# A change to a kernel

A Trainium2 kernel in raw Bass. Each change is traced through the code before it is run; then its result is given, and at the end why.

## The inputs

From the reference program:

~~~python
D_MODEL = 1024
BATCH = 1
SEQ = 256
DEPTH = 2
CHUNK = 64
HEAD_DIM = 64
ROT_DIM = HEAD_DIM // 4
ROPE_THETA = 500000.0
N_HEADS_A = 6
N_HEADS_B = 5
N_HEADS_C = 5
WIDTH_A = N_HEADS_A * HEAD_DIM
WIDTH_B = N_HEADS_B * HEAD_DIM
WIDTH_C = N_HEADS_C * HEAD_DIM
MIX_WIDTH = WIDTH_A + WIDTH_B + WIDTH_C
IDX_HEADS = 8
IDX_DIM = 64
TOPK_MAX = 256
PREV_CHUNKS = 8
BAND = (PREV_CHUNKS + 1) * CHUNK
REL_CLIP = 128
Q_BLOCK = 128
N_BRANCH = 3
FFN_HIDDEN = -(-8 * D_MODEL // (3 * 256)) * 256
RMS_EPS = 1e-6
FORGET_BIAS_LO = 2.0
FORGET_BIAS_HI = 6.0
SPLIT_SIZES = (WIDTH_A, WIDTH_A, WIDTH_A, IDX_HEADS * IDX_DIM, IDX_DIM, IDX_HEADS,
               3 * WIDTH_B, 3 * WIDTH_C, N_HEADS_C, N_BRANCH * D_MODEL)
IN_WIDTH = sum(SPLIT_SIZES)
N_MIXERS = 2
MOBA_HEADS = 16
MOBA_BLOCK = 256
MOBA_TOPK = 3
MOBA_Q_CHUNK = 32
DIL_GROUPS = ((128, 1), (512, 4), (2048, 16))
DIL_HEADS_PER_GROUP = 4
DIL_HEADS = DIL_HEADS_PER_GROUP * len(DIL_GROUPS)
DIL_BLOCK = 128
def setup_inputs(seed=0):
    out = dict(first_inputs(seed))
    for name, value in second_inputs(seed + 1).items():
        if name != "x":
            out[name + "_2"] = value
    return out
def setup_inputs(seed=0):
    import zlib
    import numpy as np
    out = dict(_drawn_inputs(seed))
    spreads = {}
    factors = {'ada_b': 3.32, 'norm1_g': 3.155}
    for name, (base, spread) in spreads.items():
        noise = np.random.default_rng([zlib.crc32(name.encode()), seed]).standard_normal(out[name].shape)
        drawn = base * np.exp(spread * noise) if base else spread * noise
        out[name] = __import__('jax').numpy.asarray(drawn.astype(out[name].dtype))
    for name, factor in factors.items():
        out[name] = (out[name] * factor).astype(out[name].dtype)
    return out
~~~

## The kernel

This version passes the check below. Parts that the changes do not touch are left out, as marked.

~~~python
from contextlib import ExitStack
import numpy as np
import concourse.bass as bass
from concourse import mybir
F32 = mybir.dt.float32
F32R = mybir.dt.float32r
I32 = mybir.dt.int32
ALU = mybir.AluOpType
ACT = mybir.ActivationFunctionType
AX_X = mybir.AxisListType.X
P = 128
S = 256
NT = S // P
D = 1024
KT = D // P
CW = 512
DEPTH = 2
DH = 64
CHUNK = 64
HA, HB, HC, HI = 6, 5, 5, 8
FFN = 2816
DFF = 4096
REL = 128
# ... lines 24 to 27 left out
RMS_EPS, LN_EPS = 1e-6, 1e-5
# ... lines 29 to 42 left out
PROJ_W = GATE + 1
IN_W = GATE + 3 * D
N_PROJ = -(-PROJ_W // CW)
N_GATE = 3 * D // CW
PROJ_SRC = (0, QB, QB + 5 * DH, QB + 10 * DH, QB + 15 * DH, QB + 20 * DH, QB + 25 * DH, FC, PROJ_W)
PROJ_DST = (0, QB, KB, VB, QC, KC, VC, FC)
def proj_pieces(j):
    out = []
    for a, b, d in zip(PROJ_SRC, PROJ_SRC[1:], PROJ_DST):
        lo, hi = max(a, j * CW), min(b, (j + 1) * CW)
        if lo >= hi:
            continue
        d += lo - a
        if out and out[-1][1] + out[-1][2] == d:
            out[-1][2] += hi - lo
        else:
# ... lines 59 to 64 stand in the diff
SPLIT = 4
def constants():
    p = np.arange(P)[:, None]
    k = np.arange(S)[None, :]
    d = P + p - k
    parts = [("ident", np.eye(P)), ("ones", np.ones((P, P)))]
    parts += [("causal", np.where(d >= 0, 0.0, NEG))]
# ... lines 72 to 75 left out
    parts.append(("inv", np.tile(inv.astype(np.float32)[None], (P, 1))))
# ... lines 77 to 81 left out
    parts.append(("eps", np.tile(np.array([[RMS_EPS, LN_EPS]]), (P, 1))))
    for g, (window, dil) in enumerate(DIL):
        parts.append((f"dil{g}", np.where((d >= 0) & (d <= window) & (d % dil == 0), 0.0, NEG)))
    at, cols = {}, 0
    for name, a in parts:
        at[name] = (cols, cols + a.shape[1])
        cols += a.shape[1]
    return np.concatenate([a for _, a in parts], 1).astype(np.float32), at
class Signal:
    def __init__(self, sem, name, book):
        self.sem, self.name, self.known, self.new = sem, name, book[0], book[1]
        self.count = 0
    def mark(self, event):
        self.count += 1
        self.new[self.name, event] = self.count
        return 1
    def at(self, event):
        return self.known[self.name, event] if self.known else 1
def plan():
    chunks, stream = [], []
    count = {"w": 0, "ada": 0, "vec": 0}
    pair = [0]
    def chunk(key, src, row0, ktiles, col0, ncols, steps=None):
        c = dict(key=key, kind="gemm", pair=pair[0] % 2, ncols=ncols, units=[])
        pair[0] += 1
        for k0 in range(0, ktiles, UNIT_K):
            n = min(UNIT_K, ktiles - k0)
            u = dict(kind="w", index=count["w"], n=n, ncols=ncols, src=(src, row0 + k0 * P, n, col0, ncols))
            u["tiles"] = [[(k0 + i, i)] for i in range(n)] if steps is None else steps[k0 // UNIT_K]
            count["w"] += 1
            c["units"].append(u)
        chunks.append(c)
        return c
    def vec(name, src, col0, ncols=CW):
# ... lines 116 to 118 left out
    def ada(l, c):
        units = []
        for i in range(KT // UNIT_K):
            units.append(dict(kind="ada", index=count["ada"], l=l, c=c, i=i))
            count["ada"] += 1
        return dict(key=("ada", l, c), kind="ada", units=units)
    def ada_vecs(l, c):
        vs = [vec(("ada_b", l, c), ("ada_b", l), c * CW)]
        if c in (2, 3):
            vs.append(vec(("norm1_g", l, c - 2), ("norm1_g", l), (c - 2) * CW))
        if c in (8, 9):
            vs.append(vec(("norm2_g", l, c - 8), ("norm2_g", l), (c - 8) * CW))
        return vs
    def put(c, vec_args=None):
        stream.extend(c["units"][:-1])
        if vec_args:
            stream.append(vec(*vec_args))
        stream.append(c["units"][-1])
    def phase(parts, adas, summed=True, lead=0, tail=0):
        units = [(l, c, n) for l, c in adas for n in range(KT // UNIT_K)]
        made = {}
        total = sum(-(-args[3] // UNIT_K) for _, args in parts) - lead - tail
        seen = sent = 0
        for vec_args, args in parts:
            done = []
            c = chunk(*args)
            for n, u in enumerate(c["units"]):
                if vec_args and n == len(c["units"]) - 1:
                    stream.append(vec(*vec_args))
                stream.append(u)
                seen += 1
                while sent * total < (seen - lead) * len(units) and sent < len(units):
                    l, a, i = units[sent]
                    if i == 0:
                        made[l, a] = ada(l, a)
                    last_ = i == KT // UNIT_K - 1
                    if last_ and summed:
                        stream.extend(ada_vecs(l, a))
                    stream.append(made[l, a]["units"][i])
                    if last_:
                        done.append(made[l, a])
                    sent += 1
            if summed:
                chunks.extend(done)
        return list(made.values())
    for c in (2, 3, 0):
        a = ada(0, c)
        chunks.append(a)
        stream.extend(a["units"])
        stream.extend(ada_vecs(0, c))
    last_shift = ada(0, 1)
    chunks.append(last_shift)
    for l in range(DEPTH):
        start = len(stream)
        parts = []
# ... lines 174 to 205 stand in the diff
        heads = (MOBA_H, DIL_H)[i]
        w = 3 * heads * DH
        for j in range(-(-w // CW)):
            n = min(CW, w - j * CW)
            put(chunk(("qkv", i, j), (("moba_w_qkv", "dil_w_qkv")[i],), 0, KT, j * CW, n))
        for cc in range(2):
            put(chunk(("wo", i, cc), (("moba_w_o", "dil_w_o")[i],), 0, heads * DH // P, cc * CW, CW))
# ... lines 213 to 215 left out
        for cc in range(2):
# ... lines 217 to 220 left out
    for kind in ("ada", "w"):
# ... lines 222 to 224 left out
    for c in chunks:
        place = c["pair"] if c["kind"] == "gemm" else ("ada", c["key"][2] % 2)
# ... lines 227 to 229 left out
def heads_one():
    out = [dict(kind="I", h=h, q=QI + h * DH, k=KI) for h in range(HI)]
    out += [dict(kind="B", h=h, q=QB + h * DH, k=KB + h * DH, v=VB + h * DH, o=(HA + h) * DH) for h in range(HB)]
    out += [dict(kind="C", h=h, q=QC + h * DH, k=KC + h * DH, v=VC + h * DH, o=(HA + HB + h) * DH) for h in range(HC)]
    out += [dict(kind="A", h=h, q=QA + h * DH, k=KA + h * DH, v=VA + h * DH, o=h * DH) for h in range(HA)]
    return out
def heads_two(i):
    n = (MOBA_H, DIL_H)[i]
    kind = "MD"[i]
    return [dict(kind=kind, h=h, q=h * DH, k=(n + h) * DH, v=(2 * n + h) * DH, o=h * DH) for h in range(n)]
def build(nc, dram, out, cat, book):
    with ExitStack() as ctx:
        program(nc, ctx, dram, out, cat, book)
def program(nc, ctx, dram, out, cat, book):
    chunks, stream = plan()
# ... lines 245 to 253 stand in the diff
        size = int(np.prod(shape[1:])) * 4
        offset = plan_at[0] if at is None else at
        if at is None:
            plan_at[0] += -(-size // 32) * 32
        top.append(offset + size)
        t = nc.alloc_sbuf_tensor_at(name, list(shape), dt, offset=offset)
        return t, offset
    X, _ = place("x_rows", [P, NT, D])
    O, _ = place("o_rows", [P, NT, D])
    HT, _ = place("turned", [P, KT + 1, 2, S], F32R)
    RAW, _ = place("raw_units", [P, NR, UNIT_K, CW])
    HI_, _ = place("hi_units", [P, NH, UNIT_K, CW], F32R)
# ... lines 266 to 272 stand in the diff
    one_end = union + max(FFN // P * 2 * S * 4 + 2 * NT * CW * 4, NT * (PROJ_W + 3 * D) * 4)
    MOD, mod_at = place("mod_rows", [P, 6 * D], at=-(-one_end // 64) * 64)
    free_at = [mod_at]
    def in_mod(name, shape):
        t, at = place(name, shape, at=free_at[0])
        free_at[0] = at + -(-int(np.prod(shape[1:])) * 4 // 32) * 32
        assert free_at[0] <= mod_at + 2 * D * 4
# ... lines 280 to 285 left out
    QKV, _ = place("qkv_rows", [P, NT, 3 * D], at=union)
    RTMP, _ = place("rotary_tmp", [P, 2, CW], at=union + DFF // P * 2 * S * 4)
    QKV_END = union + NT * 3 * D * 4
    QKT2, _ = place("qk_turned_2", [P, 3, 2 * S], at=QKV_END)
# ... lines 290 to 298 stand in the diff
    SMALL, _ = place("small", [P, 420])
    SQ = SM[:, :, :].rearrange("p a b -> p (a b)")[:, 0:NT * CW].rearrange("p (t n) -> p t n", t=NT)
    POS, _ = place("positions_int", [P, NT], I32)
    RB, _ = place("rel_rows", [DEPTH * HB, 2 * REL + 1], at=cm_at)
    RE, _ = place("rel_extended", [DEPTH * HB, 3 * P], at=cm_at + 2048)
    assert max(top) <= nc.sbuf_usable_end, (max(top), nc.sbuf_usable_end)
    scratch = nc.dram_tensor("rel_scratch", [DEPTH * HB, 3 * P], F32)
# ... lines 306 to 313 left out
    COND, CT = small(KT), small(KT)
# ... lines 315 to 320 left out
    BANK = [ctx.enter_context(nc.psum_tensor(f"bank{i}", [P, CW], F32)) for i in range(8)]
    SB_ = (4, 5)
# ... lines 323 to 325 left out
    def score_bank(pipe, h):
        return BANK[pipe["sb"][h // 2 % len(pipe["sb"])][h % 2]]
    N_SM = 3
    GATE_STEP = 2
    def sem(name):
        return ctx.enter_context(nc.semaphore(name))
# ... lines 332 to 337 stand in the diff
    bias_in = [sem(f"bias_in{h}") for h in range(HB)]
    hi_ready = signal("hi_ready")
    lo_ready = signal("lo_ready")
    unit_used = signal("unit_used")
    ada_used = signal("ada_used")
    vec_used = signal("vec_used")
    product = signal("product")
    drained = signal("drained")
# ... lines 346 to 348 left out
    rows = signal("rows")
# ... lines 350 to 353 left out
    masked = signal("masked")
# ... lines 355 to 357 left out
    headed = signal("headed")
# ... lines 359 to 361 left out
    act_chain = signal("act_chain")
    def tile_rows(src):
        name, *ix = src
        a = dram[name]
# ... lines 366 to 371 stand in the diff
        return VEC[:, v["index"] % NV, 0:v["ncols"]]
    vectors = [i for i in stream if i["kind"] == "vec"]
    def freed_by(vec):
        what, *ix = vec["name"]
        if what in ("norm1_g", "norm2_g"):
            return drained, ("ada", ix[0], ix[1] + (2 if what == "norm1_g" else 8))
        if what in ("ada_b", "b_in", "b_gate"):
            return drained, ({"ada_b": "ada", "b_in": "proj", "b_gate": "gate"}[what], *ix)
# ... lines 380 to 382 left out
    def _(sp):
        sp.dma_start(COND, dram["c"].rearrange("b (p k) -> (b p) k", p=P)).then_inc(c_in, 16)
        sp.dma_start(CON[:, :], dram["constants"][:, 0:n_const]).then_inc(const_in, 16)
        ada_seen = 0
        for item in stream:
            if item["kind"] == "vec":
                n = item["index"]
                if n >= NV:
                    signal_, event = freed_by(vectors[n - NV])
                    sp.wait_ge(signal_.sem, signal_.at(event))
                (name, *ix), col0, ncols = item["src"]
                a = dram[name]
                row = (a[ix[0]:ix[0] + 1, :] if ix else a.rearrange("(a n) -> a n", a=1))[:, col0:col0 + ncols]
                sp.dma_start(VEC[:, n % NV, 0:ncols], row.to_broadcast([P, ncols])).then_inc(vec_in[n % NV], 16)
# ... lines 397 to 412 stand in the diff
                key = item["index"]
                if key == dil_at:
                    sp.wait_ge(masked.sem, masked.at((DEPTH - 1, HI + HB + HC - 1)))
                    a0, b0 = cat["dil0"][0], cat["dil2"][1]
                    sp.dma_start(DILM[:, :, :], dram["constants"][:, a0:b0].rearrange("p (g k) -> p g k", g=3)).then_inc(dil_in, 16)
                sp.dma_start(RAW[:, item["slot"], 0:n, 0:ncols], a).then_inc(raw_in[item["slot"]], 16)
        for t in range(NT):
            if t == 0:
                sp.wait_ge(rows.sem, rows.at(("h", ("end2", 1), 0, 1)))
            else:
                sp.wait_ge(vec_used.sem, vec_used.at(("ln_mlp_b", 1, 1)))
            sp.dma_start(out[0, t * P:(t + 1) * P, :], X[:, t, :]).then_inc(out_in, 16)
        sp.wait_ge(out_in, 16 * NT)
    @block.gpsimd
    def _(pool):
# ... lines 428 to 435 stand in the diff
        def pair_free(c):
            if c["before"][0] == "mi":
                pe.wait_ge(act_side.sem, act_side.at(("relu", *c["before"][1:])))
            else:
                pe.wait_ge(drained.sem, drained.at(c["before"]))
        def unit(c, i, A, tiles=range(NT)):
# ... lines 442 to 452 stand in the diff
                        ins = pe.matmul(BANK[2 * c["pair"] + t][:, 0:w], xs[:, part, :], W[:, s, b, 0:w],
                                        start=(i == 0 and m == 0 and q == 0),
                                        stop=(i == len(c["units"]) - 1 and m == len(nt) - 1 and q == 2))
            if tiles[-1] == NT - 1:
                ins.then_inc(unit_used.sem, unit_used.mark(u["index"]))
            elif i == len(c["units"]) - 1:
                ins.then_inc(product.sem, product.mark(("first tile", c["key"])))
# ... lines 460 to 467 left out
        def turn_tile(tag, src, n, ready):
# ... lines 469 to 476 left out
            ins.then_inc(turned.sem, turned.mark((tag, "tile", n)))
# ... lines 478 to 490 left out
        def ada_sum(c):
            _, l, n = c["key"]
            if c["before"] is not None:
                pair_free(c)
            pe.wait_ge(ada_used.sem, ada_used.at(c["units"][-1]["index"]))
            pe.matmul(BANK[SB_[n % 2]][:, :], con("ones"), MOD[:, n * CW:(n + 1) * CW],
                      start=True, stop=True).then_inc(product.sem, product.mark(c["key"]))
        def gemms(A, n=None, until=None):
# ... lines 499 to 505 left out
        def turn(tag, src, groups, n, ready, ntiles=KT):
# ... lines 507 to 515 left out
            ins.then_inc(turned.sem, turned.mark((tag, g)))
        def sums():
            while todo and todo[0]["kind"] == "ada":
                ada_sum(todo.pop(0))
        def turn_and_start(tag, src, ready, A, ntiles=KT, turned_before=0, between=None):
# ... lines 521 to 530 left out
        def wide(tag, n, name):
            c = todo.pop(0)
            last = n - 1
            width = (FFN - last * CW if name == "ffo" else CW) // P
            for i in range(len(c["units"])):
                if i == 2 * last - 2:
# ... lines 537 to 542 stand in the diff
            for k in range(len(heads) + pipe["weigh"]):
                h = k - pipe["score"]
                if 0 <= h < len(heads) and h % 2 == 0:
                    pe.wait_ge(qk_turned.sem, qk_turned.at((tag, h // 2)))
                    last = h + 1 - 2 * len(pipe["sb"])
                    if last >= 0:
# ... lines 549 to 555 stand in the diff
                        rows_ = slice(n * DH, (n + 1) * DH)
                        pe.matmul(score_bank(pipe, h + n)[:, 0:S], pipe["qk"][rows_, slot, P:S], kk[rows_, :], start=True, stop=True)
                    for n in range(2):
                        rows_ = slice(n * DH, (n + 1) * DH)
                        pe.matmul(score_bank(pipe, h + n)[:, S:S + P], pipe["qk"][rows_, slot, 0:P], kk[rows_, 0:P], start=True, stop=True)\
                            .then_inc(scored.sem, scored.mark((tag, h + n)))
                if k < len(heads) and k % 2 == 0:
# ... lines 563 to 567 left out
                    for what, at in (("q", 0), ("k", S))[:2 if with_k else 1]:
                        for t in range(NT):
                            cols = KEY2[:, t, :] if one[what] == two[what] else src[:, t, one[what]:one[what] + 2 * DH]
                            ins = pe.transpose(BANK[TQ][:, at + t * P:at + (t + 1) * P], cols, con("ident"))
                    ins.then_inc(qk_in_psum.sem, qk_in_psum.mark((tag, k // 2)))
                n_tp = len(pipe["tp"])
                h = k - pipe["weigh"]
                if real(h):
# ... lines 576 to 581 left out
                    pe.matmul(bank[:, 448:512], pt[:, 2 * P:3 * P], src[:, 1, v:v + DH], start=False, stop=True)\
                        .then_inc(headed.sem, headed.mark((tag, h)))
                weave(k)
                h = k - pipe["turn"]
                if real(h):
# ... lines 587 to 592 left out
                    ins.then_inc(p_in_psum.sem, p_in_psum.mark((tag, h)))
# ... lines 594 to 596 left out
        for l in range(DEPTH):
# ... lines 598 to 603 left out
            pe.wait_ge(drained.sem, drained.at(("proj", l, N_PROJ - 1)))
            def weave(k, l=l):
                if 3 <= k < 3 + HC + 1:
                    forget_products(l, k - 3)
                if k >= GATE_STEP and todo[0]["key"][0:2] == ("gate", l):
                    c = todo[0]
                    unit(c, (k - GATE_STEP) % 4, HT)
                    if (k - GATE_STEP) % 4 == 3:
                        todo.pop(0)
            def forget_products(l, c):
                if c == 0:
                    pe.wait_ge(rows.sem, rows.at(("logf", l)))
# ... lines 616 to 618 left out
                    pe.matmul(BANK[TP][:, HC:2 * HC], con("tri")[:, P:S], lf[:, 1, :], start=False, stop=True)\
                        .then_inc(forget.sem, forget.mark((l, "cols")))
                    return
                pe.wait_ge(rows.sem, rows.at(("logf_wide", l, c - 1)))
                pe.matmul(BANK[TP][:, 0:S], LB[:, 0, :], con("tri")[:, P:3 * P], start=True, stop=False)
                pe.matmul(BANK[TP][:, 0:S], LB[:, 1, :], con("tri")[:, 0:S], start=False, stop=True)\
                    .then_inc(forget.sem, forget.mark((l, c - 1)))
# ... lines 626 to 637 left out
            pe.wait_ge(rows.sem, rows.at(("halves", l)))
# ... lines 639 to 705 left out
    def _(act):
# ... lines 707 to 714 left out
                    act.wait_ge(unit_used.sem, unit_used.at(u["index"] - NH))
                act.activation(HI_[:, s, 0:n, 0:w], RAW[:, u["slot"], 0:n, 0:w], ACT.Copy)\
                    .then_inc(hi_ready.sem, hi_ready.mark(u["index"]))
                done[0] += 1
        def prep_chunk(key, ahead=NH):
            prep(last_unit[key] + 1 + ahead)
        def turn_hi(tag, A, ntiles=KT, order=None, part=slice(None)):
            for m, g in list(enumerate(order or range(-(-ntiles // 2))))[part]:
                n = min(2, ntiles - 2 * g)
                act.wait_ge(turned.sem, turned.at((tag, g)))
                act.activation(A[:, 2 * g:2 * g + n, 0, :], BANK[(TQ, TP)[m % 2]][:, 0:n * S].rearrange("p (k s) -> p k s", k=n),
                               ACT.Copy).then_inc(turned_hi.sem, turned_hi.mark((tag, g)))
        def turn_hi_ffn(tag, j, n):
            for t in range(NT):
                act.wait_ge(turned.sem, turned.at((tag, j, t)))
                act.activation(AT[:, 4 * j:4 * j + n, 0, t * P:(t + 1) * P], BANK[(TQ, TP)[t]][:, 0:n * P].rearrange("p (k s) -> p k s", k=n),
                               ACT.Copy).then_inc(turned_hi.sem, turned_hi.mark((tag, j, t)))
        def turn_hi_tile(tag, A, n):
            t, half = n // 2, n % 2
            act.wait_ge(turned.sem, turned.at((tag, "tile", n)))
            act.activation(A[:, 4 * half:4 * half + 4, 0, t * P:(t + 1) * P],
                           BANK[(TQ, TP)[n % 2]][:, :].rearrange("p (k s) -> p k s", k=4), ACT.Copy)\
                .then_inc(turned_hi.sem, turned_hi.mark((tag, "tile", n)))
        def squares(tag, half, event, tiles=range(NT)):
# ... lines 739 to 745 left out
            ins.then_inc(act_side.sem, act_side.mark(("squares", tag, half) if len(tiles) == NT else ("squares", tag, half, *tiles)))
        def bring_root_table(tag):
            act.activation(NMR[:, 0:1], con("eps")[:, 0:1], ACT.Sqrt).then_inc(act_chain.sem, act_chain.mark(("table", tag)))
        def root(tag, dst, src, eps, scale):
            act.wait_ge(rows.sem, rows.at(("var", tag)))
            act.activation(dst, src, ACT.Sqrt, scale=scale, bias=con("eps")[:, eps:eps + 1])\
                .then_inc(act_side.sem, act_side.mark(("root", tag)))
# ... lines 753 to 767 left out
        def attention(tag, heads, weave, pipe):
            for k in range(len(heads) + pipe["score"]):
                weave(k)
                if k < len(heads) and k % 2 == 0:
                    hd, p = heads[k], k // 2
                    bank = BANK[TQ]
                    slot = pipe["qk"][:, p % pipe["n_qk"], :]
# ... lines 775 to 777 left out
                    if hd["kind"] == "I":
                        if hd["h"] == 0:
                            act.activation(KIT[:, :], bank[:, S:2 * S], ACT.Copy)\
                                .then_inc(act_chain.sem, act_chain.mark(("kit", tag)))
                        act.activation(slot[:, 0:S], bank[:, 0:S], ACT.Copy)\
                            .then_inc(qk_turned.sem, qk_turned.mark((tag, p)))
                    else:
                        act.activation(slot, bank[:, :], ACT.Copy)\
                            .then_inc(qk_turned.sem, qk_turned.mark((tag, p)))
                h = k - pipe["score"]
                if h >= 0 and heads[h]["kind"] == "I":
                    act.wait_ge(scored.sem, scored.at((tag, h)))
                    if h >= N_SM:
                        act.wait_ge(masked.sem, masked.at((tag, h - N_SM)))
                    act.activation(SM[:, h % N_SM, :], score_bank(pipe, h)[:, 0:3 * P], ACT.Relu)\
                        .then_inc(exped.sem, exped.mark((tag, h)))
                elif h >= 0:
                    act.wait_ge(masked.sem, masked.at((tag, h)))
# ... lines 796 to 798 left out
                    act.activation(SM[:, h % N_SM, 0:S], SM[:, h % N_SM, 0:S], ACT.Exp, bias=NM[:, m + 1:m + 2],
                                   accum_out=RS[:, m + 1:m + 2]).then_inc(exped.sem, exped.mark((tag, h)))
        def bias_rows(l):
            for h in range(HB):
                rel = bass.AP(scratch, (l * HB + h) * 3 * P, [[1, P], [1, S]])
                act.dma_start(MB[:, h, :], rel).then_inc(bias_in[h], 16)
# ... lines 805 to 808 left out
        act.activation(CT, COND, ACT.Tanh, scale=0.5).then_inc(act_side.sem, act_side.mark("cond"))
        for what, dst in (("sin", SIN), ("cos", COS)):
            act.wait_ge(rows.sem, rows.at(what))
            act.activation(dst, dst, ACT.Sin).then_inc(act_side.sem, act_side.mark(what))
        act.wait_ge(rows.sem, rows.at("rel"))
# ... lines 814 to 820 left out
        for l in range(DEPTH):
            if l == 0:
                turn_hi(("n1", l), HT, part=slice(0, 2))
                prep(3)
                turn_hi(("n1", l), HT, part=slice(2, 4))
                prep(NH)
                act.wait_ge(scratch_in, 16)
# ... lines 828 to 833 stand in the diff
                act.activation(GATES[:, :, j * CW:(j + 1) * CW], GATES[:, :, j * CW:(j + 1) * CW], ACT.Tanh, scale=0.5)\
                    .then_inc(act_side.sem, act_side.mark(("gate", l, j)))
            def weave(k, l=l):
                if k == 1:
                    act.wait_ge(rows.sem, rows.at(("nabs", l)))
                    act.activation(ZE, ZA, ACT.Exp).then_inc(act_side.sem, act_side.mark(("ze", l)))
                if k == 2:
                    act.wait_ge(rows.sem, rows.at(("zu", l)))
                    act.activation(ZL, ZU, ACT.Ln).then_inc(act_side.sem, act_side.mark(("zl", l)))
                prep(first + min(max(k - GATE_STEP, 0) + 1, 4 * N_GATE) + 3)
                if k >= 6 + GATE_STEP and (k - 6 - GATE_STEP) % 4 == 0:
                    gate_tanh((k - 6 - GATE_STEP) // 4)
            attention(l, heads_one(), weave, ONE)
# ... lines 847 to 855 stand in the diff
                    prep_chunk(("branch", l, cc, b), 3)
                    if (cc, b) == (1, "C"):
                        turn_hi(("y", l), AT, part=slice(0, 2))
            turn_hi(("y", l), AT, part=slice(2, 4))
            prep_chunk(("wout", l, 0))
            squares(("n2", l), 0, (rows, ("x", ("mid1", l), 0)))
            across_norm(("wout", l, 1), ("n2", l), ("mid1", l), ("n2", l))
            n_ff = -(-FFN // CW)
            for j in range(n_ff):
# ... lines 865 to 867 left out
                for t in range(NT):
                    if j >= 2:
                        act.wait_ge(drained.sem, drained.at(("ffu", l, j - 2)))
                    ins = act.activation(TG[:, j % 2, t, 0:n], banks[t][:, 0:n], ACT.Tanh, scale=0.5)
                ins.then_inc(act_side.sem, act_side.mark(("tg", l, j)))
# ... lines 873 to 875 left out
            first = by_key[("ffo", l, 0)]["units"][0]["index"]
# ... lines 877 to 882 left out
        for i in range(2):
# ... lines 884 to 887 left out
            if i == 1:
                act.wait_ge(rows.sem, rows.at("group_max"))
                act.activation(NM[:, 0:3 * 4 * NT], MX[:, 0:3 * 4 * NT], ACT.Exp)\
                    .then_inc(act_side.sem, act_side.mark("group_exp"))
# ... lines 892 to 894 left out
            for j in range(DFF // CW):
                prep_chunk(("mi", i, j))
                banks = product_ready(act, ("mi", i, j))
                if j >= 2:
                    act.wait_ge(rows.sem, rows.at(("a2", i, j - 2)))
                for t in range(NT):
                    ins = act.activation(RT[:, j % 2, t, :], banks[t][:, :], ACT.Relu)
                ins.then_inc(act_side.sem, act_side.mark(("relu", i, j)))
                if j:
                    turn_hi_ffn(("a2", i), j - 1, CW // P)
            first = by_key[("mo", i, 0)]["units"][0]["index"]
# ... lines 906 to 910 left out
    def _(dve):
        v = nc.vector
        step = [0]
        def link(ins):
            step[0] += 1
            ins.then_inc(chain.sem, chain.mark(step[0]))
            dve.wait_ge(chain.sem, step[0])
        def tell(ins, signal_, event):
            ins.then_inc(signal_.sem, signal_.mark(event))
# ... lines 920 to 922 left out
        pos_in_stream = {}
# ... lines 924 to 926 left out
        ada_units = [(n, i) for n, i in enumerate(ring) if i["kind"] == "ada"]
        ada_done = [0]
        ada_pending = []
        ada_order = [c["key"] for c in chunks if c["kind"] == "ada"]
        ada_drained = []
        def may_begin(l, c):
            earlier = [key for key in ada_order[:ada_order.index(("ada", l, c))] if key[2] % 2 == c % 2]
            return not earlier or earlier[-1] in ada_drained
# ... lines 935 to 954 stand in the diff
        def ada_drain(key):
            _, l, c = key
            cols = slice(c * CW, (c + 1) * CW)
            b = vec_ready(dve, ("ada_b", l, c))
            bank = product_ready(dve, key)[0]
            ada_drained.append(key)
            name = {2: "norm1_g", 3: "norm1_g", 8: "norm2_g", 9: "norm2_g"}.get(c)
            if name is None:
                tell(v.tensor_tensor(MOD[:, cols], bank[:, :], b, ALU.add), drained, key)
# ... lines 964 to 966 left out
            tell(v.scalar_tensor_tensor(MOD[:, cols], bank[:, :], 1.0, g, ALU.add, ALU.mult), drained, key)
        order = [c["key"] for c in chunks]
        def before(key):
            i = order.index(key)
            nxt = next((c for c in chunks[i + 1:] if c["kind"] == "gemm"), None)
            if nxt is not None:
                ada_upto(pos_in_stream[min(nxt["units"][-1]["index"] + 1, len(pos_in_stream) - 1)])
        def after(key):
            i = order.index(key) + 1
            while i < len(order) and order[i][0] == "ada":
                ada_upto(1 + max(n for n, u in ada_units if (u["l"], u["c"]) == order[i][1:]))
                ada_drain(order[i])
                i += 1
        def turn_lo(tag, A, ntiles=KT, order=None, part=slice(None)):
# ... lines 981 to 998 left out
        def scaled(half, coef, tiles=range(NT)):
            for t in tiles:
                cols = slice(half * CW, (half + 1) * CW)
# ... lines 1002 to 1009 left out
        def h_rows(tag, shift, halves=range(2)):
            for half in halves:
                for t in range(NT):
                    cols = slice(half * CW, (half + 1) * CW)
# ... lines 1014 to 1033 left out
        def across_rms(key, gain, factor, tmp_of, event, tag, coef, shift, next_tag):
            def take(t, step):
                if step == 0:
                    bank = tile_ready(dve, key, t)
                    ins = v.scalar_tensor_tensor(tmp_of(t), bank[:, :], factor, MOD[:, gain + CW:gain + 2 * CW], ALU.mult, ALU.mult)
                    if t:
                        tell(ins, drained, key)
# ... lines 1041 to 1045 left out
            def norm(t):
# ... lines 1047 to 1053 left out
                for half in range(2):
                    cols = slice(half * CW, (half + 1) * CW)
# ... lines 1056 to 1069 left out
        def attention(tag, heads, mask_of, weave, pipe, outputs, late=None):
            for k in range(len(heads) + pipe["weigh"]):
# ... lines 1072 to 1102 left out
                if 0 <= h < len(heads) and heads[h]["kind"] != "I":
                    dve.wait_ge(p_in_psum.sem, p_in_psum.at((tag, h)))
                    if h >= pipe["n_pt"] and heads[h - pipe["n_pt"]]["kind"] != "I":
                        dve.wait_ge(headed.sem, headed.at((tag, h - pipe["n_pt"])))
                    tell(v.tensor_copy(pipe["pt"][:, h % pipe["n_pt"], :], BANK[pipe["tp"][h % n_tp]][:, 0:3 * P]), p_turned, (tag, h))
        def scaled_output(tag):
            def put(h, hd, bank):
                m = 2 * h
                dve.wait_ge(exped.sem, exped.at((tag, h)))
                link(v.reciprocal(RR[:, m:m + 2], RS[:, m:m + 2]))
                dve.wait_ge(headed.sem, headed.at((tag, h)))
                tell(v.tensor_tensor(O[:, :, hd["o"]:hd["o"] + DH], bank[:, 384:512].rearrange("p (t d) -> p t d", t=NT),
                                RR[:, m:m + 2].unsqueeze(2).to_broadcast([P, NT, DH]), ALU.mult),
                    head_out, (tag, h))
# ... lines 1117 to 1145 left out
        for n, c in enumerate((2, 3, 0)):
            ada_upto(KT // UNIT_K * (n + 1))
            if n:
                ada_drain(("ada", 0, (2, 3, 0)[n - 1]))
# ... lines 1150 to 1155 left out
        ada_drain(("ada", 0, 0))
        for l in range(DEPTH):
            if l == 0:
# ... lines 1159 to 1164 left out
                ada_drain(("ada", 0, 1))
# ... lines 1166 to 1170 left out
            def rope(col, n, l):
                for t in range(NT):
# ... lines 1173 to 1177 left out
                    v.tensor_tensor(a, x1, cs, ALU.mult)
                    v.tensor_tensor(b, x2, sn, ALU.mult)
                    v.tensor_tensor(c, x2, cs, ALU.mult)
                    link(v.tensor_tensor(d, x1, sn, ALU.mult))
                    v.tensor_tensor(x1, a, b, ALU.subtract)
# ... lines 1183 to 1189 stand in the diff
                    for at, to, m in proj_pieces(j):
                        ins = v.tensor_tensor(PROJ[:, t, to:to + m], banks[t][:, at:at + m], b[:, at:at + m], ALU.add)
                tell(ins, drained, key)
                if j == 1:
                    rope(QA, 2 * HA, l)
# ... lines 1195 to 1216 left out
            def logf_wide(c, l=l):
                for t in range(NT):
                    ins = v.tensor_scalar(LB[:, t, :], con("ones"), LF[:, t * HC + c:t * HC + c + 1], None, ALU.mult)
                say(ins, ("logf_wide", l, c))
            def mask_of(hd, l=l):
                if hd["kind"] == "B":
                    return MB[:, hd["h"], ::-1], MB[:, hd["h"], 0:P][:, ::-1]
                if hd["kind"] == "C":
# ... lines 1225 to 1232 stand in the diff
                    dve.wait_ge(forget.sem, forget.at((l, "cols")))
                    link(v.tensor_copy(F8, BANK[TP][:, 0:2 * HC]))
                    logf_wide(0)
                elif 4 <= k < 4 + HC:
                    c = k - 4
                    dve.wait_ge(forget.sem, forget.at((l, c)))
                    v.scalar_tensor_tensor(CM[:, c, 0:S], BANK[TP][:, 0:S], F8[:, HC + c:HC + c + 1], con("causal"), ALU.subtract, ALU.add)
                    link(v.scalar_tensor_tensor(CM[:, c, S:S + P], BANK[TP][:, 0:P], F8[:, c:c + 1], con("causal")[:, P:S], ALU.subtract, ALU.add))
                    if c + 1 < HC:
                        logf_wide(c + 1)
                if HI - HB <= k < HI:
                    h = k - (HI - HB)
                    dve.wait_ge(bias_in[h], 16 * (l + 1))
                    link(v.scalar_tensor_tensor(MB[:, h, :], MB[:, h, :], 1 / SCALE, con("band")[:, ::-1], ALU.mult, ALU.add))
            def late(k, l=l):
# ... lines 1248 to 1260 stand in the diff
                        ins = v.max(MAX8[:, a:a + 8], IDX[:, cols])
                    link(ins)
                    for a, cols in ((0, slice(0, S)), (8, slice(S, S + P))):
                        ins = v.match_replace(IDX[:, cols], MAX8[:, a:a + 8], IDX[:, cols], PICKED)
                    link(ins)
                    if r == TOPK // 8 - 1:
                        link(v.tensor_scalar(IDX[:, :], IDX[:, :], PICKED, NEG, ALU.not_equal, ALU.mult))
            attention(l, heads_one(), mask_of, weave, ONE, scaled_output(l), late)
# ... lines 1269 to 1274 stand in the diff
                for t in range(NT):
                    g = GATES[:, t, j * CW:(j + 1) * CW]
                    ins = v.scalar_tensor_tensor(O[:, t, cc * CW:(cc + 1) * CW] if b == "C" else g, g, 1.0, banks[t][:, :], ALU.add, ALU.mult)
                tell(ins, drained, key)
# ... lines 1279 to 1298 left out
            def add_to_x(key, gain, factor, tmp_of, event, coef):
                cc = key[-1]
# ... lines 1301 to 1304 left out
                tell(ins, drained, key)
# ... lines 1306 to 1316 left out
            for j in range(n_ff):
# ... lines 1318 to 1324 left out
                tell(ins, drained, kg)
# ... lines 1326 to 1332 left out
                tell(ins, drained, ku)
# ... lines 1334 to 1342 left out
        def residual(key):
# ... lines 1344 to 1347 left out
            tell(ins, drained, key)
# ... lines 1349 to 1351 left out
        def across_ln(key, tag, names, next_tag):
            g_name, b_name, i = names
            def take(t, step):
                xs = X[:, t, CW:2 * CW]
                if step == 0:
                    bank = tile_ready(dve, key, t)
                    ins = v.scalar_tensor_tensor(xs, xs, ALPHA, bank[:, :], ALU.mult, ALU.add)
                    if t:
                        tell(ins, drained, key)
# ... lines 1361 to 1466 left out
def unit_index(key):
    chunks, _ = plan()
# ... lines 1469 to 1491 left out
~~~

## The check

Each version is built for the chip and then run in the instruction-level simulator with its race detector on. The run must end, and the outputs must be finite and agree with the reference within bounds. A version can fail by a data race, a semaphore race, a deadlock, NaN or inf, wrong values, a read of memory that it has not written, or a refusal by the build. The simulator fills memory that was never written with NaN and refuses most reads of bytes that still belong to an earlier tile.

## Change 1, to the kernel above

~~~diff
--- before.py
+++ after.py
@@ -59,6 +59,8 @@
             out.append([lo - j * CW, d, hi - lo])
     return out
 NR = 5
+NG, NC = 6, 3
+ADA_HOME = (("gates",) * 8 + ("masks",) * 4, ("masks",) * 6 + ("gates",) * 4 + ("masks",) * 2)
 NH = 5
 NV = 5
 UNIT_K = 2
@@ -174,32 +176,45 @@
         for j in range(N_PROJ):
             n = min(CW, PROJ_W - j * CW)
             parts.append(((("b_in", l, j), ("b_in", l), j * CW, n), (("proj", l, j), ("w_in", l), 0, KT, j * CW, n)))
-        phase(parts, [(l, c) for c in (4, 5, 6, 7)], lead=SPLIT)
+        phase(parts, [(l, c) for c in ((4, 5, 6, 7), (6, 7, 8, 9))[l]], lead=(SPLIT, 6)[l])
         if l == 0:
             at = [n for n in range(start, len(stream)) if stream[n]["kind"] == "w"][1] + 1
             stream[at:at] = last_shift["units"] + ada_vecs(0, 1)
         parts = []
         for j in range(N_GATE):
             parts.append(((("b_gate", l, j), ("b_in", l), GATE + j * CW), (("gate", l, j), ("w_in", l), 0, KT, GATE + j * CW, CW)))
-        late = phase(parts, [(l, 8), (l, 9)], summed=False)
+        phase(parts, [])
+        late = [ada(l, 8), ada(l, 9)] if l == 0 else []
+        late_units = [u for a in late for u in a["units"]]
+        def send_late(n):
+            stream.extend(late_units[:n])
+            del late_units[:n]
         for cc in range(D // CW):
             for b, k0, kn, st in (("C", 5, 3, [[[(8, 0)], [(6, 1)]], [[(7, 0)]]]),
                                   ("B", 3, 3, [[[(3, 0)], [(4, 1)]], [[(5, 0)]]]),
                                   ("A", 0, 3, [[[(0, 0)], [(1, 1)]], [[(2, 0)]]])):
                 put(chunk(("branch", l, cc, b), ("w_branch", l), k0 * P, kn, cc * CW, CW, steps=st))
-        for a in late:
-            stream.extend(ada_vecs(*a["key"][1:]))
+                send_late({(0, "A"): 3, (1, "B"): 1, (1, "A"): 1}.get((cc, b), 0))
         for cc in range(D // CW):
-            put(chunk(("wout", l, cc), ("w_out", l), 0, KT, cc * CW, CW))
+            c = chunk(("wout", l, cc), ("w_out", l), 0, KT, cc * CW, CW)
+            for n, u in enumerate(c["units"]):
+                stream.append(u)
+                send_late(1)
             if cc == 0:
+                for a in late:
+                    stream.extend(ada_vecs(*a["key"][1:]))
                 chunks.extend(late)
         parts = []
         for j in range(-(-FFN // CW)):
             n = min(CW, FFN - j * CW)
             parts.append((None, (("ffg", l, j), ("w_ffn_in", l), 0, KT, j * CW, n)))
             parts.append((None, (("ffu", l, j), ("w_ffn_in", l), 0, KT, FFN + j * CW, n)))
-        phase(parts, [(l, 10), (l, 11)] + [(l + 1, c) for c in range(4) if l + 1 < DEPTH], lead=SPLIT, tail=8)
-        for cc in range(D // CW):
+        if l + 1 < DEPTH:
+            parts.append((None, (("ffo", l, 0), ("w_ffn_out", l), 0, FFN // P, 0, CW)))
+            phase(parts, [(l, 10), (l, 11)] + [(l + 1, c) for c in range(6)], lead=SPLIT, tail=3)
+        else:
+            phase(parts, [(l, 10), (l, 11)], lead=SPLIT, tail=8)
+        for cc in range(1 if l + 1 < DEPTH else 0, D // CW):
             put(chunk(("ffo", l, cc), ("w_ffn_out", l), 0, FFN // P, cc * CW, CW))
     stream.extend(vec(("final_g", h), ("final_g",), h * CW) for h in range(2))
     for i in range(2):
@@ -245,9 +260,18 @@
     by_key = {c["key"]: c for c in chunks}
     vec_of = {i["name"]: i for i in stream if i["kind"] == "vec"}
     ring = [i for i in stream if i["kind"] != "vec"]
-    for n, i in enumerate(ring):
+    w_ring = [i for i in ring if i["kind"] == "w"]
+    for n, i in enumerate(w_ring):
         i["slot"], i["turn"] = n % NR, n // NR
-        i["evicts"] = ring[n - NR] if n >= NR else None
+        i["evicts"] = w_ring[n - NR] if n >= NR else None
+    ada_ring = [i for i in ring if i["kind"] == "ada"]
+    for home, size in (("gates", NG), ("masks", NC)):
+        last_in = {}
+        mine = [i for i in ada_ring if ADA_HOME[i["l"]][i["c"]] == home]
+        for n, i in enumerate(mine):
+            i["home"], i["slot"], i["turn"] = home, n % size, n // size
+            i["evicts"] = last_in.get(n % size)
+            last_in[n % size] = i
     plan_at = [-(-nc.sbuf_base // 64) * 64]
     top = []
     def place(name, shape, dt=F32, at=None):
@@ -266,7 +290,8 @@
     LO, _ = place("lo_units", [P, NH, UNIT_K, CW], F32R)
     VEC, _ = place("row_vectors", [P, NV, CW])
     PROJ, union = place("proj_rows", [P, NT, PROJ_W])
-    GATES, _ = place("gate_rows", [P, NT, 3 * D])
+    GATES, gates_at = place("gate_rows", [P, NT, 3 * D])
+    ADA_G, _ = place("ada_units", [P, NG, UNIT_K, CW], at=gates_at)
     AT, _ = place("turned_wide", [P, DFF // P, 2, S], F32R, at=union)
     TG, _ = place("ffn_tanh", [P, 2, NT, CW], at=union + FFN // P * 2 * S * 4)
     RT, _ = place("mlp_relu", [P, 2, NT, CW], at=union + DFF // P * 2 * S * 4)
@@ -290,9 +315,11 @@
     PT2, _ = place("probs_turned_2", [P, 3, 3 * P], at=QKV_END + 3 * 2 * S * 4)
     plan_at[0] = -(-max(top) // 64) * 64
     SM, _ = place("scores", [P, 3, 3 * P])
-    PT, _ = place("probs_turned", [P, 2, 3 * P])
+    PT, pt_at = place("probs_turned", [P, 2, 3 * P])
     MB, _ = place("bias_masks", [P, HB, S])
     CM, cm_at = place("forget_masks", [P, HC, 3 * P])
+    ADA_M, _ = place("ada_units_2", [P, NC, UNIT_K, CW], at=pt_at)
+    assert pt_at + NC * UNIT_K * CW * 4 <= cm_at + HC * 3 * P * 4
     n_const = cat["eps"][1]
     CON, _ = place("constants", [P, n_const])
     DILM, _ = place("dilated_masks", [P, 3, S], at=cm_at)
@@ -332,6 +359,7 @@
     def signal(name):
         return Signal(sem(name), name, book)
     raw_in = [sem(f"raw_in{i}") for i in range(NR)]
+    ada_in = {"gates": [sem(f"ada_in{i}") for i in range(NG)], "masks": [sem(f"ada_in_2_{i}") for i in range(NC)]}
     vec_in = [sem(f"vec_in{i}") for i in range(NV)]
     x_in, c_in, pos_in, const_in, rel_in = (sem(n) for n in ("x_in", "c_in", "pos_in", "const_in", "rel_in"))
     scratch_in, dil_in, out_in = sem("scratch_in"), sem("dil_in"), sem("out_in")
@@ -366,6 +394,8 @@
         return a[ix[0]] if ix else (a[0] if len(a.shape) == 3 else a)
     def raw_ready(e, u):
         e.wait_ge(raw_in[u["slot"]], 16 * (u["turn"] + 1))
+    def ada_raw(u):
+        return (ADA_G if u["home"] == "gates" else ADA_M)[:, u["slot"], :, :]
     def vec_ready(e, name):
         v = vec_of[name]
         e.wait_ge(vec_in[v["index"] % NV], 16 * (v["index"] // NV + 1))
@@ -397,16 +427,20 @@
                 continue
             old = item["evicts"]
             if old is not None and old["kind"] == "w":
-                sp.wait_ge(lo_ready.sem, lo_ready.at(old["index"]))
+                sp.wait_ge(lo_ready.sem, lo_ready.at((old["index"], old["n"] - 1)))
             elif old is not None:
                 sp.wait_ge(ada_used.sem, ada_used.at(old["index"]))
             if item["kind"] == "ada":
                 l, c, i = item["l"], item["c"], item["i"]
                 ada_seen += 1
+                if (l, c, i) == (1, 6, 0):
+                    sp.wait_ge(rows.sem, rows.at(("x", ("end", 0), 1, 1)))
+                if (l, c, i) in ((0, 8, 0), (1, 10, 0)):
+                    sp.wait_ge(headed.sem, headed.at((l, len(heads_one()) - 1)))
                 if ada_seen == KT:
                     sp.dma_start(X[:, :, :], dram["x"][0].rearrange("(t p) d -> p t d", p=P)).then_inc(x_in, 16)
                 src = dram["ada_w"][l].rearrange("(p k) n -> p k n", p=P)[:, i * UNIT_K:(i + 1) * UNIT_K, c * CW:(c + 1) * CW]
-                sp.dma_start(RAW[:, item["slot"], :, :], src).then_inc(raw_in[item["slot"]], 16)
+                sp.dma_start(ada_raw(item), src).then_inc(ada_in[item["home"]][item["slot"]], 16)
             else:
                 src, row0, n, col0, ncols = item["src"]
                 a = tile_rows(src)[row0:row0 + n * P, col0:col0 + ncols].rearrange("(k p) n -> p k n", p=P)
@@ -428,8 +462,9 @@
         for u in (i for i in ring if i["kind"] == "w"):
             s, n, w = u["index"] % NH, u["n"], u["ncols"]
             pool.wait_ge(hi_ready.sem, hi_ready.at(u["index"]))
-            pool.tensor_tensor(LO[:, s, 0:n, 0:w], RAW[:, u["slot"], 0:n, 0:w], HI_[:, s, 0:n, 0:w].bitcast(F32),
-                               ALU.subtract).then_inc(lo_ready.sem, lo_ready.mark(u["index"]))
+            for b in range(n):
+                pool.tensor_tensor(LO[:, s, b, 0:w], RAW[:, u["slot"], b, 0:w], HI_[:, s, b, 0:w].bitcast(F32),
+                                   ALU.subtract).then_inc(lo_ready.sem, lo_ready.mark((u["index"], b)))
     @block.tensor
     def _(pe):
         todo = [c for c in chunks]
@@ -442,11 +477,12 @@
             u = c["units"][i]
             if i == 0 and tiles[0] == 0 and c["before"] is not None:
                 pair_free(c)
-            pe.wait_ge(lo_ready.sem, lo_ready.at(u["index"]))
             s, w = u["index"] % NH, u["ncols"]
             nt = [(a, b) for tile in u["tiles"] for a, b in tile]
             for t in tiles:
                 for m, (a, b) in enumerate(nt):
+                    if t == tiles[0]:
+                        pe.wait_ge(lo_ready.sem, lo_ready.at((u["index"], b)))
                     xs = A[:, a, :, t * P:(t + 1) * P]
                     passes = ((0, HI_), (0, LO), (1, HI_))
                     for q, (part, W) in enumerate(passes):
@@ -537,6 +573,7 @@
                     turn_ffn(pe, turned, turned_lo, rows, drained, tag, last, width, BANK, TQ, TP, O, con)
                 pe.wait_ge(turned_lo.sem, turned_lo.at((tag, i // 2, 1)))
                 unit(c, i, AT)
+            sums()
             ending(AT)
         def attention(tag, heads, src, weave, pipe):
             real = lambda h: 0 <= h < len(heads) and heads[h]["kind"] != "I"
@@ -549,7 +586,7 @@
                         by = exped if heads[last]["kind"] == "I" else masked
                         pe.wait_ge(by.sem, by.at((tag, last)))
                     if h == 0 and heads[0]["kind"] == "I":
-                        pe.wait_ge(drained.sem, drained.at(("ada", tag, 7)))
+                        pe.wait_ge(drained.sem, drained.at(("ada", tag, (7, 9)[tag])))
                     slot = h // 2 % pipe["n_qk"]
                     kk = KIT[:, :] if heads[h]["kind"] == "I" else pipe["qk"][:, slot, S:2 * S]
                     for n in range(2):
@@ -828,6 +865,9 @@
                 bias_rows(0)
             for j in range(N_PROJ):
                 prep_chunk(("proj", l, j))
+                if (l, j) == (1, 0):
+                    act.wait_ge(ada_used.sem, ada_used.at(by_key["ada", 1, 5]["units"][-1]["index"]))
+                    bias_rows(1)
             first = by_key[("gate", l, 0)]["units"][0]["index"]
             def gate_tanh(j, l=l):
                 act.wait_ge(drained.sem, drained.at(("gate", l, j)))
@@ -847,9 +887,6 @@
             prep_chunk(("gate", l, N_GATE - 1))
             if (len(heads_one()) + ONE["score"] - 1 - 6 - GATE_STEP) // 4 < N_GATE - 1:
                 gate_tanh(N_GATE - 1)
-            if l + 1 < DEPTH:
-                act.wait_ge(masked.sem, masked.at((l, HI + HB - 1)))
-                bias_rows(l + 1)
             turn_hi(("o", l), HT, order=(3, 2, 1, 0))
             for cc in range(2):
                 for b in "CBA":
@@ -935,20 +972,21 @@
         def ada_upto(n):
             while ada_done[0] < len(ada_units) and ada_units[ada_done[0]][0] < n:
                 _, u = ada_units[ada_done[0]]
-                if u["i"] == 0 and u["c"] not in (8, 9):
+                if u["i"] == 0:
                     if not may_begin(u["l"], u["c"]):
                         return
                 ada_done[0] += 1
                 cols = slice(u["c"] * CW, (u["c"] + 1) * CW)
-                raw_ready(dve, u)
-                partial = MOD[:, cols] if u["c"] in (8, 9) else BANK[SB_[u["c"] % 2]][:, :]
+                dve.wait_ge(ada_in[u["home"]][u["slot"]], 16 * (u["turn"] + 1))
+                raw = ada_raw(u)
+                partial = BANK[SB_[u["c"] % 2]][:, :]
                 for k in range(UNIT_K):
                     kt = u["i"] * UNIT_K + k
                     if kt == 0:
-                        link(v.tensor_scalar(partial, RAW[:, u["slot"], k, :], COND[:, kt:kt + 1], None, ALU.mult))
+                        link(v.tensor_scalar(partial, raw[:, k, :], COND[:, kt:kt + 1], None, ALU.mult))
                         continue
                     total = MOD[:, cols] if kt == KT - 1 else partial
-                    ins = v.scalar_tensor_tensor(total, RAW[:, u["slot"], k, :], COND[:, kt:kt + 1], partial, ALU.mult, ALU.add)
+                    ins = v.scalar_tensor_tensor(total, raw[:, k, :], COND[:, kt:kt + 1], partial, ALU.mult, ALU.add)
                     if k < UNIT_K - 1:
                         link(ins)
                 tell(ins, ada_used, u["index"])
@@ -1183,7 +1221,8 @@
                     link(v.tensor_tensor(x2, c, d, ALU.add))
             for j in range(N_PROJ):
                 key = ("proj", l, j)
-                before(key)
+                if j < N_PROJ - 1:
+                    before(key)
                 b = vec_ready(dve, ("b_in", l, j))
                 banks = product_ready(dve, key)
                 for t in range(NT):
@@ -1225,8 +1264,7 @@
                     return CM[:, hd["h"], 0:S], CM[:, hd["h"], S:S + P]
                 return IDX[:, 0:S], IDX[:, S:S + P]
             first = by_key[("gate", l, 0)]["units"][0]["index"]
-            def weave(k, l=l, first=first):
-                ada_upto(pos_in_stream[first + min(max(k - GATE_STEP, 0) + 4, 4 * N_GATE - 1)])
+            def weave(k, l=l):
                 if k in (1, 2):
                     log_forget(k - 1)
                 if k == 3:
@@ -1248,13 +1286,11 @@
                 u = k - GATE_STEP
                 if u > 0 and u % 4 == 0:
                     key = ("gate", l, u // 4 - 1)
-                    before(key)
                     b = vec_ready(dve, ("b_gate", l, u // 4 - 1))
                     banks = product_ready(dve, key)
                     j = u // 4 - 1
                     v.tensor_tensor(GATES[:, 0, j * CW:(j + 1) * CW], banks[0][:, :], b, ALU.add)
                     tell(v.tensor_tensor(GATES[:, 1, j * CW:(j + 1) * CW], banks[1][:, :], b, ALU.add), drained, key)
-                    after(key)
                 r = k - (HI + 2)
                 if 0 <= r < TOPK // 8:
                     for a, cols in ((0, slice(0, S)), (8, slice(S, S + P))):
@@ -1269,6 +1305,8 @@
             def branch_out(cc, b):
                 n = "ABC".index(b)
                 key = ("branch", l, cc, b)
+                if l == 0 and cc == 1:
+                    ada_upto(1 + ada_units[32 + "CBA".index(b)][0])
                 banks = product_ready(dve, key)
                 j = (n * D + cc * CW) // CW
                 dve.wait_ge(act_side.sem, act_side.at(("gate", l, j)))
~~~

### Trace

1. Hunks in order.
 - Constants `NG, NC = 6, 3` and the table `ADA_HOME`.
 - `plan()`: the ada chunks move. Layer 0 has 4–7 beside proj, 8–9 beside branch/wout, and 10–11 plus layer 1's 0–5 beside FFN and ffo 0. Layer 1 has 6–9 beside proj and 10–11 beside FFN.
 - RAW becomes a ring of w units only. Ada units get `home`, `slot`, `turn` and `evicts`.
 - `ADA_G` lies over GATES; `ADA_M` lies over PT/MB/CM.
 - New semaphores `ada_in`; new helper `ada_raw`.
 - SP: two added waits and a changed destination.
 - Pool: LO per k-tile, marks `(index, b)`. PE: waits per `b`.
 - `wide` gains `sums()`. Attention start waits ada 7 or 9.
 - ACT: `bias_rows(1)` moves to proj (1,0).
 - DVE: partials always in banks 4/5; `before`/`after`/`ada_upto` removed from gates; `before` skipped at the last proj; `ada_upto` added in `branch_out`.

2. Sizes. ADA_G is 6·2·512·4 = 24576 B per partition, and GATES is 2·3072·4 = 24576 B, an exact fit. PT is 3072, MB 5120, CM 7680, together 15872. ADA_M takes 12288, so the new assert holds. No net space is added.

3. LO split. Could PE read LO or HI before it is ready? PE waits `lo_ready.at((u["index"], b))` before the first use of each `b`, on the first tile of each call. The steps tables name every `b` (C: 0,1, then 0). The count is cumulative, so reaching `(index, n-1)` needs all earlier increments. SP's wait `(old["index"], old["n"] - 1)` therefore covers the last read of RAW. LO's slot reuse stays behind `hi_ready`, which follows `unit_used` of index − NH. Each pool operand is SBUF, legal for that engine.

4. ADA_G against its hosts. Layer 0's chunks 0–7 land before any gate write; DVE itself reads them and later writes GATES, after the ada drains. In FFN, AT spans 22·2·256·4 = 45056 B and TG ends at 53248 from `union`, both ending inside GATES. Which ada uses "gates" then? None: (0,10), (0,11) and (1,0–5) are "masks". Layer 1's 6–9 return to "gates" behind `rows.at(("x", ("end", 0), 1, 1))`, which follows ffo 1 and so every AT and TG read.

5. Can that SP wait lock? Lead 6 puts (1,6,0) after proj unit 7. A `before(ffo 1)` reaches only the position of proj unit 5, ahead of (1,6,0). All ffo units precede it in the stream. No cycle.

6. Layer 1 proj schedule: 32 units, total 26, 16 ada units. Last ada units fall at seen 11, 18, 24 and 31, thus after proj 2, 4, 5 and 7. (1,8) starts at 20, with (1,6) drained after proj 2; (1,9) starts at 26, with (1,7) drained after proj 4. `before(proj 6)` already covers everything up to the first gate unit. Skipping it at proj 7 only keeps DVE from looking further; `after` drains (1,9). PE's first score waits drain 9, which closes banks 4/5.

7. ADA_M against its hosts. (0,8,0) and (1,10,0) wait `headed` of the last head. PE's last PT read is then done, and DVE's MB and CM reads precede the probabilities. `bias_rows(1)` writes MB after `ada_used` of the last (1,5) unit, the last "masks" unit before (1,10). CM and PT of layer 1 are written by DVE after its own reads of those units. RB and RE belong to the start of the program.

8. DILM sits at `cm_at`, which is ADA_M's slot 2. Its DMA waits only `masked` of layer 1's last C head. Does (1,10)/(1,11) use slot 2 after or during it? That depends on `dil_at`, whose line is left out. If it is a unit of the second part's qkv, RAW's ring orders it: `lo_ready` of ffo units follows `unit_used` of earlier units, and PE summed (1,11) before those. No fault follows from the printed lines.

9. Layer 0's late units. Ada units before them: 12 + 4 + 16 = 32, so `ada_units[32..34]` are (0,8,0–2). Stream: 8.0–8.2 after (0,A), 8.3 after (1,B), 9.0 after (1,A), 9.1–9.3 inside wout 0. Slots: 8.3 evicts 8.0 (read at branch 1,C), 9.0 evicts 8.1 (at 1,B), 9.1 evicts 8.2 (at 1,A). The sixth branch unit ahead of 8.0 needs `lo_ready` of the first, which ACT preps during attention. No lock there.

10. Then 9.2 evicts 8.3, and SP stops after wout 0's second unit until DVE uses 8.3. Who does that before waiting on wout 0's product? Only a `before(key)` in `add_to_x` could, reaching through wout 1's last unit. Those lines (1301 to 1304) are left out. With it, 9.3 comes after unit 2 and all flows; without it, DVE and SP would wait on each other. The printed lines do not decide it.

11. Banks 4/5 as partials for 8 and 9 after attention: DVE has waited on the last heads, so PE's score writes and ACT's reads precede. `may_begin` requires 6 and 7 drained. PE's `ada_sum` follows `ada_used` of the chunk's last unit, and the total then sits in MOD. No bank clash.

12. FFN of layer 0: 59 units, lead 4, tail 3, total 52, 32 ada units. (1,3) ends at 42 (ffg 5), (1,4) at 48 (ffu 5), (1,5) at 55, inside ffo 0. Hence `sums()` in `wide`, since (1,5) follows ffo 0 in `chunks`. If DVE takes (1,5) ahead of draining ffu 5, unit 55 needs `lo_ready` of unit 50, whose HI slot needs `unit_used` of 45, in ffu 5. PE reaches that with only ffu 4 drained. ACT's prep lines there are partly left out. MOD: layer 1's 0–5 overwrite shift1, scale1 and gate1 of layer 0, read before FFN.

13. The vectors of (0,8) and (0,9), four in a ring of five, come after wout 0's units; `ada_drain` waits for them after wout 0. Removed waits: `masked` before `bias_rows` is subsumed by `ada_used` of (1,5), whose DMA chain follows `headed` of layer 0.

14. Weighing. Every new alias except DILM over slot 2 has a closing wait in print. The riskiest new access is ADA_G's reuse over AT and TG, closed by the `("end", 0), 1, 1` wait. The open points are a deadlock around 8.3 in wout 0 and DILM over slot 2, both hanging on unseen lines. The forecast is a pass, with a hang as the likeliest alternative.

Verdict before the run: it passes the check (chance of passing: 66 in 100).

### Result

The version deadlocked.

~~~text
DeadlockException: Deadlock detected!
simulate(): machine quiescent with 18 timeline(s) still parked — deadlock:
  core 0 I-11787: parked on SemWait { wait: SyncWait { sync_type: semaphore, id: 100, ant_name: Some("raw_in0"), wait_mode: sem_ge_imm, wait_value: Some(240), wait_reg: None }, receive_overhead_ns: 4 }
  core 0 I-14534: parked on SemWait { wait: SyncWait { sync_type: semaphore, id: 140, ant_name: Some("turned_hi"), wait_mode: sem_ge_imm, wait_value: Some(11), wait_reg: None }, receive_overhead_ns: 7 }
  core 0 I-1590: parked on SemWait { wait: SyncWait { sync_type: semaphore, id: 132, ant_name: Some("hi_ready"), wait_mode: sem_ge_imm, wait_value: Some(71), wait_reg: None }, receive_overhead_ns: 35 }
[cut]
~~~

## Trying a fix

Step 10 names the stall, but the cycle closes before wout 0's product. `raw_in0` at 240 is turn 14, w unit 70, wout 0's third; `hi_ready` 71 is its HI copy. SP sends (0,9) unit 2 before it, which evicts (0,8) unit 3. ACT's `prep_chunk(("branch", l, cc, b), 3)` for (1, "A") reaches 67 + 3 = 70 before `turn_hi(("y", l), AT, part=slice(2, 4))`. `turned_hi` 11 is 4 + 4 + the third y group, likely awaited by DVE's left-out `turn_lo`. DVE took only `ada_units[32..34]`, so (0,8) unit 3 stays unused. The `ada_upto` added in `branch_out` can take it, and (0,9) unit 0 too, since unit 3 of (0,9) evicts that ahead of w unit 71. The message is cut.

~~~diff
--- before.py
+++ after.py
@@ -1307,5 +1307,5 @@
                 key = ("branch", l, cc, b)
                 if l == 0 and cc == 1:
-                    ada_upto(1 + ada_units[32 + "CBA".index(b)][0])
+                    ada_upto(1 + ada_units[{"C": 32, "B": 33, "A": 36}[b]][0])
                 banks = product_ready(dve, key)
                 j = (n * D + cc * CW) // CW
~~~

Before (1, "A") DVE now takes (0,8) units 2 and 3 and (0,9) unit 0. Their evicted units are already used, and the w units ahead of them need no later DVE work. SP can then send everything through wout 0. Bank 5 is free, since (0,7) is drained and attention is over. The remaining risks are later and unrun: the denser FFN ada stream, (1,5) ahead of ffu 5, and DILM over slot 2, so a hidden second fault is possible. Chance of passing: 69 in 100.

The patched version passed the check.

The run confirms that taking (0,8) unit 3 and (0,9) unit 0 before (1, "A") ends the deadlock; the patched version was not run on a chip. It cures the fault and keeps the change's stream. DVE now waits for those two transfers before it drains branch (1, "A"). No run tested the index 36 against 35, so the need for (0,9) unit 0 is not proven. The waiter at `turned_hi` 11 was guessed from left-out lines.

## Why change 1 failed

SP issues in stream order, so a transfer that waits for its slot holds back every unit behind it. The rule comes from the code of SP's loop and from the message. With `NC` = 3 the late units need their evicted ones used while the stream is still short of what ACT prepares ahead.

Before the change, the ada units of chunks 8 and 9 travelled beside the gate units. DVE took them in `weave` during attention, so none stood between the branch and wout units.

A chip would hang too: the Trainium skill's page "Debugging Trainium Hangs" names an unsatisfiable set of semaphore waits as a usual cause.

The trace in hindsight. Step 10 found SP stopped on (0,9) unit 2 behind (0,8) unit 3, then looked only at who might use the latter before wout 0's product. It claimed: "With it, 9.3 comes after unit 2 and all flows". That was false: a `before(key)` in `add_to_x` would come too late, because the ring closes earlier, at the y turn.

No step traced ACT's look-ahead in the branch loop. The printed `prep(last_unit[key] + 1 + ahead)` and the y turn printed after it, counted against the stream, would have shown that ACT stops on w unit 70 before it finishes that turn. That DVE needs the rest of the turn before it takes (0,8) unit 3 rests on left-out lines.

Step 14 left a deadlock around (0,8) unit 3 in wout 0 as an open point beside DILM. The patched version keeps DILM over slot 2 and passed the check.

To carry over. When extra transfers that wait for a consumer are put into an in-order DMA stream, list every engine that looks ahead in that stream, and check that the consumer's release of the evicted slot does not depend on work queued behind that look-ahead.
